# Regrouping the output-projection weight units into convolution and GDN halves, with split loads and an earlier place for the first feed-forward units

A Trainium2 kernel in raw Bass, reviewed for correctness before it was run.

## The reference

~~~python
import math
import jax, jax.numpy as jnp
from jax import lax
import numpy as np
D_MODEL = 1024
BATCH = 1
SEQ = 256
DEPTH = 2
DEC_BATCH = 8
DEC_SEQ = 4
PAST_LEN = 2048
PAGE_SIZE = 128
N_GDN_HEADS = 4
GDN_HEAD_DIM = 128
GDN_WIDTH = N_GDN_HEADS * GDN_HEAD_DIM
GDN_CONV_WIDTH = 4
GDN_CHUNK = 64
CONF_WIDTH = D_MODEL - GDN_WIDTH
CONF_GROUPS = 4
CONF_KERNEL = 31
D_FF_DENSE = 2816
N_EXPERTS = 8
TOP_K = 2
D_FF_EXPERT = 3584
MOE_BLOCK = 128
N_DENSE_LAYERS = (DEPTH + 1) // 2
N_MOE_LAYERS = DEPTH // 2
N_MOD = 6
RMS_EPS = 1e-6
LN_EPS = 1e-5
QKV_WIDTH = 3 * GDN_WIDTH
IN_WIDTH = QKV_WIDTH + GDN_WIDTH + 2 * N_GDN_HEADS + 2 * CONF_WIDTH
kernel_name = "hybrid_gdn_conformer_adaln_moe_step"
def rms_norm(x, g):
    xf = x.astype(jnp.float32)
    y = xf * lax.rsqrt(jnp.mean(xf * xf, axis=-1, keepdims=True) + RMS_EPS)
    return (y * g.astype(jnp.float32)).astype(x.dtype)
def l2_normalize(x):
    return x * lax.rsqrt(jnp.sum(x * x, axis=-1, keepdims=True) + 1e-6)
def causal_depthwise_conv(x, buf, w):
    width = w.shape[0]
    xp = jnp.concatenate([buf.astype(x.dtype), x], axis=1)
    y = lax.conv_general_dilated(xp, w[:, None, :].astype(x.dtype), window_strides=(1,), padding="VALID",
                                 dimension_numbers=("NWC", "WIO", "NWC"), feature_group_count=x.shape[-1])
    return y, xp[:, xp.shape[1] - (width - 1):]
def gated_delta_rule(q, k, v, g, beta, s0):
    bsz, seq, nh, dk = q.shape
    dv = v.shape[-1]
    c = math.gcd(seq, GDN_CHUNK)
    n = seq // c
    def chunks(t):
        t = t.reshape((bsz, n, c, nh) + t.shape[3:])
        return jnp.moveaxis(t, 3, 1)
    q, k, v, g, beta = chunks(q), chunks(k), chunks(v), chunks(g), chunks(beta)
    gc = jnp.cumsum(g, axis=-1)
    incl = jnp.tril(jnp.ones((c, c), dtype=bool))
    strict = jnp.tril(jnp.ones((c, c), dtype=bool), -1)
    decay = jnp.exp(jnp.where(incl, gc[..., :, None] - gc[..., None, :], -jnp.inf))
    kb = k * beta[..., None]
    a_mat = jnp.where(strict, jnp.einsum("bhnid,bhnjd->bhnij", kb, k) * decay, 0.0)
    eye = jnp.eye(c, dtype=q.dtype)
    t_inv = lax.linalg.triangular_solve(eye + a_mat, jnp.broadcast_to(eye, a_mat.shape),
                                        left_side=True, lower=True, unit_diagonal=True)
    u = jnp.einsum("bhnij,bhnjd->bhnid", t_inv, v * beta[..., None])
    w = jnp.einsum("bhnij,bhnjd->bhnid", t_inv, kb * jnp.exp(gc)[..., None])
    qk = jnp.where(incl, jnp.einsum("bhnid,bhnjd->bhnij", q, k) * decay, 0.0)
    q_dec = q * jnp.exp(gc)[..., None]
    k_dec = k * jnp.exp(gc[..., -1:] - gc)[..., None]
    g_last = jnp.exp(gc[..., -1])
    def step(s, inp):
        w_n, u_n, qd_n, kd_n, qk_n, gl_n = inp
        v_new = u_n - jnp.einsum("bhik,bhkv->bhiv", w_n, s)
        o_n = jnp.einsum("bhik,bhkv->bhiv", qd_n, s) + jnp.einsum("bhij,bhjv->bhiv", qk_n, v_new)
        s = s * gl_n[..., None, None] + jnp.einsum("bhik,bhiv->bhkv", kd_n, v_new)
        return s, o_n
    xs = tuple(jnp.moveaxis(t, 2, 0) for t in (w, u, q_dec, k_dec, qk, g_last))
    s_final, o = lax.scan(step, s0, xs)
    o = jnp.moveaxis(o, 0, 2).reshape(bsz, nh, seq, dv)
    return jnp.moveaxis(o, 1, 2), s_final
def gdn_mixer(qkv_in, z, b_raw, a_raw, conv_buf, s0, w_conv, a_log, dt_bias, g_out):
    bsz, seq, _ = qkv_in.shape
    f32 = jnp.float32
    qkv, new_buf = causal_depthwise_conv(qkv_in, conv_buf, w_conv)
    qkv = jax.nn.silu(qkv.astype(f32)).reshape(bsz, seq, 3, N_GDN_HEADS, GDN_HEAD_DIM)
    q = l2_normalize(qkv[:, :, 0]) * (GDN_HEAD_DIM ** -0.5)
    k = l2_normalize(qkv[:, :, 1])
    v = qkv[:, :, 2]
    beta = jax.nn.sigmoid(b_raw.astype(f32))
    g = -jnp.exp(a_log.astype(f32)) * jax.nn.softplus(a_raw.astype(f32) + dt_bias.astype(f32))
    o, s = gated_delta_rule(q, k, v, g, beta, s0.astype(f32))
    o = rms_norm(o, g_out) * jax.nn.silu(z.astype(f32).reshape(bsz, seq, N_GDN_HEADS, GDN_HEAD_DIM))
    return o.reshape(bsz, seq, GDN_WIDTH).astype(qkv_in.dtype), new_buf, s.astype(s0.dtype)
def conformer_conv(u, gate, buf, w_dw, b_dw, g_ln, b_ln):
    bsz, seq, _ = u.shape
    h = u * jax.nn.sigmoid(gate)
    y, new_buf = causal_depthwise_conv(h, buf, w_dw)
    y = (y + b_dw).astype(jnp.float32).reshape(bsz, seq, CONF_GROUPS, CONF_WIDTH // CONF_GROUPS)
    mu = jnp.mean(y, axis=-1, keepdims=True)
    var = jnp.mean(jnp.square(y - mu), axis=-1, keepdims=True)
    y = ((y - mu) * lax.rsqrt(var + LN_EPS)).reshape(bsz, seq, CONF_WIDTH) * g_ln.astype(jnp.float32) + b_ln.astype(jnp.float32)
    return jax.nn.silu(y).astype(u.dtype), new_buf
def swiglu(x, wg, wu, wd):
    return (jax.nn.silu(x @ wg) * (x @ wu)) @ wd
def moe_swiglu(h, w_r, b_r, wg, wu, wd):
    n_tok, dm = h.shape
    logits = h.astype(jnp.float32) @ w_r.astype(jnp.float32) + b_r.astype(jnp.float32)
    probs = jax.nn.softmax(logits, axis=-1)
    top_p, top_e = lax.top_k(probs, TOP_K)
    top_p = top_p / jnp.sum(top_p, axis=-1, keepdims=True)
    n_asg = n_tok * TOP_K
    flat_e = top_e.reshape(n_asg)
    flat_p = top_p.reshape(n_asg)
    flat_tok = jnp.arange(n_asg, dtype=jnp.int32) // TOP_K
    order = jnp.argsort(flat_e)
    se, stok, sp = flat_e[order], flat_tok[order], flat_p[order]
    counts = jnp.bincount(flat_e, length=N_EXPERTS)
    padded = (counts + MOE_BLOCK - 1) // MOE_BLOCK * MOE_BLOCK
    pad_end = jnp.cumsum(padded)
    pad_start = pad_end - padded
    start = jnp.cumsum(counts) - counts
    dest = pad_start[se] + jnp.arange(n_asg) - start[se]
    n_blocks = (n_asg + MOE_BLOCK - 1) // MOE_BLOCK + N_EXPERTS
    n_slots = n_blocks * MOE_BLOCK
    slot_tok = jnp.full((n_slots,), n_tok, jnp.int32).at[dest].set(stok)
    block_e = jnp.minimum(jnp.searchsorted(pad_end, jnp.arange(n_blocks) * MOE_BLOCK, side="right"), N_EXPERTS - 1)
    h_pad = jnp.concatenate([h, jnp.zeros((1, dm), h.dtype)], axis=0)
    xb = h_pad[slot_tok].reshape(n_blocks, MOE_BLOCK, dm)
    def expert_block(args):
        xblk, e = args
        return swiglu(xblk, wg[e], wu[e], wd[e])
    yb = lax.map(expert_block, (xb, block_e)).reshape(n_slots, dm)
    contrib = yb[dest] * sp[:, None].astype(h.dtype)
    return jax.ops.segment_sum(contrib, stok, num_segments=n_tok)
def decoder_trunk(x, c, gdn_conv0, gdn_state0, conf_conv0, params):
    (w_ada, b_ada, g_norm1, g_norm2, w_in, w_gdn_conv, a_log, dt_bias, g_gdn_out,
     w_conf_dw, b_conf_dw, g_conf_ln, b_conf_ln, w_out,
     w_ff_gate, w_ff_up, w_ff_down, w_router, b_router, w_exp_gate, w_exp_up, w_exp_down, g_final) = params
    bsz, seq, _ = x.shape
    o1 = QKV_WIDTH
    o2 = o1 + GDN_WIDTH
    o3 = o2 + N_GDN_HEADS
    o4 = o3 + N_GDN_HEADS
    o5 = o4 + CONF_WIDTH
    new_s, new_conv, new_conf = [], [], []
    for layer in range(DEPTH):
        mod = (jax.nn.silu(c) @ w_ada[layer] + b_ada[layer])[:, None, :]
        shift1, scale1, gate1, shift2, scale2, gate2 = jnp.split(mod, N_MOD, axis=-1)
        h = rms_norm(x, g_norm1[layer]) * (1 + scale1) + shift1
        proj = h @ w_in[layer]
        qkv_in, z, b_raw, a_raw, glu_u, glu_g = jnp.split(proj, [o1, o2, o3, o4, o5], axis=-1)
        o_a, buf_a, s_a = gdn_mixer(qkv_in, z, b_raw, a_raw, gdn_conv0[layer], gdn_state0[layer],
                                    w_gdn_conv[layer], a_log[layer], dt_bias[layer], g_gdn_out[layer])
        o_b, buf_b = conformer_conv(glu_u, glu_g, conf_conv0[layer], w_conf_dw[layer], b_conf_dw[layer],
                                    g_conf_ln[layer], b_conf_ln[layer])
        x = x + gate1 * (jnp.concatenate([o_a, o_b], axis=-1) @ w_out[layer])
        h = rms_norm(x, g_norm2[layer]) * (1 + scale2) + shift2
        idx = layer // 2
        if layer % 2 == 0:
            f = swiglu(h, w_ff_gate[idx], w_ff_up[idx], w_ff_down[idx])
        else:
            f = moe_swiglu(h.reshape(bsz * seq, D_MODEL), w_router[idx], b_router[idx],
                           w_exp_gate[idx], w_exp_up[idx], w_exp_down[idx]).reshape(bsz, seq, D_MODEL)
        x = x + gate2 * f
        new_s.append(s_a)
        new_conv.append(buf_a)
        new_conf.append(buf_b)
    return rms_norm(x, g_final), jnp.stack(new_s), jnp.stack(new_conv), jnp.stack(new_conf)
def setup_inputs(seed: int = 0) -> dict:
    key = jax.random.key(seed)
    ks = jax.random.split(key, 32)
    f32 = jnp.float32
    D = D_MODEL
    def nrm(i, shape, scale):
        return jax.random.normal(ks[i], shape, f32) * scale
    dt = jnp.exp(jax.random.uniform(ks[14], (DEPTH, N_GDN_HEADS), f32, math.log(1e-3), math.log(1e-1)))
    return {
        "x_prompt": nrm(0, (BATCH, SEQ, D), 1.0),
        "x_sample": nrm(1, (DEC_BATCH, DEC_SEQ, D), 1.0),
        "c_prompt": nrm(2, (BATCH, D), 1.0),
        "c_sample": nrm(3, (DEC_BATCH, D), 1.0),
        "state_gdn": nrm(4, (DEPTH, DEC_BATCH, N_GDN_HEADS, GDN_HEAD_DIM, GDN_HEAD_DIM), 0.1),
        "state_gdn_conv": nrm(5, (DEPTH, DEC_BATCH, GDN_CONV_WIDTH - 1, QKV_WIDTH), 1.0),
        "state_conf_conv": nrm(6, (DEPTH, DEC_BATCH, CONF_KERNEL - 1, CONF_WIDTH), 0.5),
        "w_ada": nrm(7, (DEPTH, D, N_MOD * D), 0.5 * D ** -0.5),
        "b_ada": nrm(8, (DEPTH, N_MOD * D), 0.01),
        "g_norm1": 1.0 + nrm(9, (DEPTH, D), 0.01),
        "g_norm2": 1.0 + nrm(10, (DEPTH, D), 0.01),
        "w_in": nrm(11, (DEPTH, D, IN_WIDTH), D ** -0.5),
        "w_gdn_conv": nrm(12, (DEPTH, GDN_CONV_WIDTH, QKV_WIDTH), GDN_CONV_WIDTH ** -0.5),
        "a_log": jnp.log(jax.random.uniform(ks[13], (DEPTH, N_GDN_HEADS), f32, 1.0, 16.0)),
        "dt_bias": dt + jnp.log(-jnp.expm1(-dt)),
        "g_gdn_out": 1.0 + nrm(15, (DEPTH, GDN_HEAD_DIM), 0.01),
        "w_conf_dw": nrm(16, (DEPTH, CONF_KERNEL, CONF_WIDTH), CONF_KERNEL ** -0.5),
        "b_conf_dw": nrm(17, (DEPTH, CONF_WIDTH), 0.01),
        "g_conf_ln": 1.0 + nrm(18, (DEPTH, CONF_WIDTH), 0.01),
        "b_conf_ln": nrm(19, (DEPTH, CONF_WIDTH), 0.01),
        "w_out": nrm(20, (DEPTH, D, D), D ** -0.5),
        "w_ff_gate": nrm(21, (N_DENSE_LAYERS, D, D_FF_DENSE), D ** -0.5),
        "w_ff_up": nrm(22, (N_DENSE_LAYERS, D, D_FF_DENSE), D ** -0.5),
        "w_ff_down": nrm(23, (N_DENSE_LAYERS, D_FF_DENSE, D), D_FF_DENSE ** -0.5),
        "w_router": nrm(24, (N_MOE_LAYERS, D, N_EXPERTS), D ** -0.5),
        "b_router": nrm(25, (N_MOE_LAYERS, N_EXPERTS), 0.01),
        "w_exp_gate": nrm(26, (N_MOE_LAYERS, N_EXPERTS, D, D_FF_EXPERT), D ** -0.5),
        "w_exp_up": nrm(27, (N_MOE_LAYERS, N_EXPERTS, D, D_FF_EXPERT), D ** -0.5),
        "w_exp_down": nrm(28, (N_MOE_LAYERS, N_EXPERTS, D_FF_EXPERT, D), D_FF_EXPERT ** -0.5),
        "g_final": 1.0 + nrm(29, (D,), 0.01),
    }
def reference(x_prompt, x_sample, c_prompt, c_sample, state_gdn, state_gdn_conv, state_conf_conv,
              w_ada, b_ada, g_norm1, g_norm2, w_in, w_gdn_conv, a_log, dt_bias, g_gdn_out,
              w_conf_dw, b_conf_dw, g_conf_ln, b_conf_ln, w_out,
              w_ff_gate, w_ff_up, w_ff_down, w_router, b_router, w_exp_gate, w_exp_up, w_exp_down, g_final):
    params = (w_ada, b_ada, g_norm1, g_norm2, w_in, w_gdn_conv, a_log, dt_bias, g_gdn_out,
              w_conf_dw, b_conf_dw, g_conf_ln, b_conf_ln, w_out,
              w_ff_gate, w_ff_up, w_ff_down, w_router, b_router, w_exp_gate, w_exp_up, w_exp_down, g_final)
    bsz = x_prompt.shape[0]
    dt = x_prompt.dtype
    zero_s = jnp.zeros((DEPTH, bsz, N_GDN_HEADS, GDN_HEAD_DIM, GDN_HEAD_DIM), dt)
    zero_conv = jnp.zeros((DEPTH, bsz, GDN_CONV_WIDTH - 1, QKV_WIDTH), dt)
    zero_conf = jnp.zeros((DEPTH, bsz, CONF_KERNEL - 1, CONF_WIDTH), dt)
    y_prompt, s_p, conv_p, conf_p = decoder_trunk(x_prompt, c_prompt, zero_conv, zero_s, zero_conf, params)
    y_sample, s_s, conv_s, conf_s = decoder_trunk(x_sample, c_sample, state_gdn_conv, state_gdn,
                                                  state_conf_conv, params)
    return (y_prompt, y_sample, s_p, conv_p, conf_p, s_s, conv_s, conf_s)
_drawn_inputs = setup_inputs
def setup_inputs(seed=0):
    import zlib
    import numpy as np
    out = dict(_drawn_inputs(seed))
    spreads = {}
    factors = {'g_norm1': 3.609,
     'g_norm2': 5.345,
     'g_gdn_out': 3.754,
     'b_conf_dw': 6.306,
     'g_conf_ln': 8.0,
     'b_conf_ln': 7.801,
     'g_final': 5.842}
    for name, (base, spread) in spreads.items():
        noise = np.random.default_rng([zlib.crc32(name.encode()), seed]).standard_normal(out[name].shape)
        drawn = base * np.exp(spread * noise) if base else spread * noise
        out[name] = __import__('jax').numpy.asarray(drawn.astype(out[name].dtype))
    for name, factor in factors.items():
        out[name] = (out[name] * factor).astype(out[name].dtype)
    return out
~~~

## The kernel before

This version passed the check below.

Parts that the change does not touch are left out, as marked.

~~~python
from contextlib import ExitStack
import numpy as np
import concourse.bass as bass
from concourse import mybir
F32 = mybir.dt.float32
F32R = mybir.dt.float32r
I32 = mybir.dt.int32
ACT = mybir.ActivationFunctionType
ALU = mybir.AluOpType
AX = mybir.AxisListType
P = 128
D = 1024
KD = D // P
DEPTH = 2
TP, NB, TD = 256, 8, 4
TS = NB * TD
T = TP + TS
NC_ = 1 + NB
H = 4
QKV_T = 3 * H
CW = 4
CK = 31
CT = 4
MODS = 6
FT = 2816 // P
NE = 8
FC = 3584 // 512
QPAD = TP + CW - 1 + NB * (TD + CW - 1)
CPAD = TP + CK - 1 + NB * (TD + CK - 1)
QSAMP, QSEG = TP + CW - 1, TD + CW - 1
CSAMP, CSEG = TP + CK - 1, TD + CK - 1
QOUT = QPAD - (CW - 1)
UNIT = 2048
NRAW, NSPLIT, LEAD = 6, 3, 2
N_ADA, N_IN, N_OUT, N_UP, N_DOWN = 24, 12, 4, FT, FT * KD // 16
PER_EXPERT = FC * 6
M_ADA = N_ADA // 2
M_FIRST = 2 * KD // 4
ADA_HEAD = [(0, m) for m in range(M_FIRST)]
ADA_BEHIND = [dict(enumerate([(0, m) for m in range(M_FIRST, M_ADA)], 1)), dict(enumerate([(1, m) for m in range(8, M_ADA)], 2))]
ADA_NORM = {1: [(1, m) for m in range(M_FIRST)], 2: [(1, m) for m in range(M_FIRST, 8)]}
SPLIT_IN = [range(1, 8), range(1, 7)]
def ada_pair_keys(l, m):
    return [("ada", l, 2 * m + half) for half in range(2)]
SEQUENCE = sum((ada_pair_keys(*p) for p in ADA_HEAD), [])
for _l in range(DEPTH):
    for _i in range(N_IN):
        SEQUENCE.append(("in", _l, _i))
        if _i in ADA_BEHIND[_l]:
            SEQUENCE += ada_pair_keys(*ADA_BEHIND[_l][_i])
    SEQUENCE += [("out", _l, _i) for _i in range(N_OUT)]
    if _l == 0:
        SEQUENCE += [("up", 0, _i) for _i in range(LEAD)] + sum((ada_pair_keys(*p) for p in ADA_NORM[1]), [])
        SEQUENCE += [("up", 0, _i) for _i in range(LEAD, N_UP)] + [("down", 0, _i) for _i in range(N_DOWN)]
        SEQUENCE += sum((ada_pair_keys(*p) for p in ADA_NORM[2]), [])
LANDS = {key: u for u, key in enumerate(SEQUENCE)}
U_MOE = len(SEQUENCE)
N_UNITS = U_MOE + NE * PER_EXPERT
STORED = [("ada", l, v) for l in range(DEPTH) for v in range(N_ADA)]
STORED += [(_kind, l, i) for l in range(DEPTH) for _kind, _n in (("in", N_IN), ("out", N_OUT)) for i in range(_n)]
STORED += [("up", 0, i) for i in range(N_UP)] + [("down", 0, i) for i in range(N_DOWN)]
STORED_AT = {key: n for n, key in enumerate(STORED)}
U_OUT = [STORED_AT["out", l, 0] for l in range(DEPTH)]
U_UP, U_DOWN = STORED_AT["up", 0, 0], STORED_AT["down", 0, 0]
def is_split(key):
    return key[0] in ("up", "down") or key[0] == "in" and key[2] in SPLIT_IN[key[1]]
SPLIT_UNITS = [u for u, key in enumerate(SEQUENCE) if is_split(key)]
SPLIT_AT = {u: n for n, u in enumerate(SPLIT_UNITS)}
ADA_AT = {u: n for n, u in enumerate(u for u, key in enumerate(SEQUENCE) if key[0] == "ada")}
OUT_AT = {LANDS["out", l, i]: N_OUT * l + i for l in range(DEPTH) for i in range(N_OUT)}
IN_AT = {u: n for n, u in enumerate(u for u, key in enumerate(SEQUENCE) if key[0] == "in" and not is_split(key))}
S_UP, S_DOWN, S_MOE = SPLIT_AT[LANDS["up", 0, 0]], SPLIT_AT[LANDS["down", 0, 0]], len(SPLIT_UNITS)
S_AFTER = [S_UP, S_MOE]
MOE_SHIFT = U_MOE - S_MOE
def unit_of(s):
    return SPLIT_UNITS[s] if s < S_MOE else s + MOE_SHIFT
def in_unit(l, i):
    return STORED_AT["in", l, i]
def ada_unit_of(l, v):
    return STORED_AT["ada", l, v]
def in_split(l, i):
    return SPLIT_AT[LANDS["in", l, i]]
COL_Z, COL_B, COL_U, COL_G = 1536, 2048, 2056, 2568
I_QKV, I_Z = CT, CT + QKV_T // 2
CONF_UNITS = tuple(range(CT))
_conf = [[COL_U + c * P, COL_G + c * P] for c in range(CT)]
IN_COLS = sum(_conf, []) + [m * P for m in range(QKV_T)] + [COL_Z + h * P for h in range(H)]
COLUMNS_IN = 316
N_CONV = QKV_T // 2
TAPS_IN = [[0, 0, 25, 8, 16, 8, 17, 13, 9, 4, 8, 5, 5, 6], [0, 0, 24, 8, 16, 13, 11, 10, 14, 3, 8, 6, 5, 6]]
SUMS_IN = {3: 0, 5: 1, 7: 2, 11: 3}
SCATTER_AT = range(1, 17, 2)
GATED_AT = range(18, 34, 2)
GATHER_AT = (18, 21, 24, 27, 30)
def expert_units():
    order = []
    for c in range(FC):
# ... lines 98 to 107 left out
_sizes = []
for _l in range(DEPTH):
    _sizes += [(f"b_ada{_l}", MODS * KD), (f"g1{_l}", KD), (f"g2{_l}", KD), (f"wq{_l}", QKV_T * CW),
               (f"wc{_l}", CT * CK), (f"bc{_l}", CT), (f"gln{_l}", CT), (f"bln{_l}", CT), (f"gout{_l}", 1),
               (f"wab{_l}", KD * 8), (f"alog{_l}", 12), (f"dt{_l}", 12)]
_sizes += [("wr", KD * NE), ("br", 3 * NE), ("gf", KD)]
PCOL, NPAR = columns(_sizes)
FAR = 30000.0
LOG_EXP = "natural_log_exp_and_others"
LEVELS = [2, 4, 8, 16, 32, 64]
CCOL, NCONST = columns(
    [("ones", P), ("comb", NC_), ("eps6", 1), ("eps5", 1), ("epsq", 1), ("one", 1), ("ident", P), ("tri", P), ("after", P), ("m1l", P), ("m1t", P)]
    + [(f"mt{s}", P) for s in LEVELS] + [("outA", P), ("outQ", P), ("outAS", TS), ("outQS", TS)]
    + [("before", P), ("iota", P), ("triS", P), ("afterS", P), ("seqp", NB),
       ("ipart", 1), ("valid", 1),
       ("rank", 3 * NE), ("eye8", NE + 1)])
C_HEAD = CCOL["ident"][0]
def constants():
# ... lines 126 to 140 left out
    put("outQ", np.where(i <= j, FAR, -FAR))
    put("before", i < j)
    put("iota", np.broadcast_to(j, (P, P)))
    same = (i // TD == j // TD) & (i < TS) & (j < TS)
# ... lines 145 to 156 left out
    put("rank", np.broadcast_to(NE - np.tile(np.arange(NE), 3)[None, :], (P, 3 * NE)))
    put("eye8", np.eye(NE))
    return c
class Steps:
    def __init__(self, eng, sem, at=0, extra=None):
        self.eng, self.sem, self.n, self.extra = eng, sem, at, extra
    def __call__(self, instruction):
        self.n += 1
        instruction.then_inc(self.sem, 1)
        self.eng.wait_ge(self.sem, self.n if self.extra is None else self.extra + self.n)
def later(value, it=None, per=0):
    return value if it is None else it * per + value
def program(nc, units, x_in, c_in, par_in, const_in, gdn_in, qst_in, cst_in,
            y_out, gdnp_out, gdns_out, qst_out, cst_out):
    ctx = ExitStack()
    with ctx:
        base = (nc.sbuf_base + 63) // 64 * 64
        room = nc.sbuf_usable_end - base - 64
        ctx.enter_context(nc.sbuf_tensor("arena", [P, room // 4], F32))
# ... lines 176 to 178 left out
        def keep(name, cols, dt=F32):
# ... lines 180 to 182 left out
            return at(name, offset, cols, dt)
        raw = [keep(f"raw{i}", UNIT) for i in range(NRAW)]
        whi = [keep(f"whi{i}", UNIT, F32R) for i in range(NSPLIT)]
        wlo = [keep(f"wlo{i}", UNIT, F32R) for i in range(NSPLIT)]
# ... lines 187 to 204 left out
        modrow = [[at(f"modrow{t}_{i}", r0 + o + 2048 * i, 512) for i in range(n)]
                  for t, (o, n) in enumerate(((18432, 3), (27648, 2), (36864, 3)))]
        sqx = [at(f"sqx{n}", r0 + o, KD * T) for n, o in enumerate((9216, 18432, 0, 18432, 36864))]
        qkv = at("qkv", r0 + 36864, QKV_T * T)
        zs = at("zs", r0 + 50688, H * T)
# ... lines 210 to 214 left out
        ksq, qsq = at("ksq", r0, H * TP), at("qsq", r0 + 4096, H * TP)
        krs = [at(f"krs{b}", r0 + o, H * P) for b, o in enumerate((10240, 16384))]
        qrs = [at(f"qrs{b}", r0 + o, H * P) for b, o in enumerate((14336, 8192))]
        ssq, srs = sg[:, 0:2 * H * TS], sg[:, 2 * H * TS:4 * H * TS]
        csq = at("csq", r0 + 84480, CT * T)
# ... lines 220 to 222 left out
        convs += [at(f"conv{i}", r0 + 32256 + 1280 * i, COLUMNS_IN)[:, :] for i in range(2)]
        place_of = [{n: 2048 * (8 * b + i) for i, n in enumerate(names)} for b in range(2)]
        place_of[1].update(AT=32768, dq=34816)
        names.remove("L")
        blk = [{n: at(f"{n}{b}", r0 + place_of[b][n], H * P) for n in names} for b in range(2)]
        blk[0]["L"], blk[1]["L"] = at("L0", r0 + place_of[0]["L"], H * P), ctmp[:, 0:H * P]
        S = at("S", r0 + 78336, H * P)
# ... lines 230 to 233 left out
        small_of = {n: at(f"{n}2", r0 + o + 512 * i, H * TS) for o, names_ in ((0, ("da", "dq", "AT", "L")),
                                                                             (14336, ("LT", "PM", "MT", "er")))
                    for i, n in enumerate(names_)}
        blk.append(small_of)
        gate_room = [blk[0]["MT"], blk[1]["MT"], S]
# ... lines 239 to 262 left out
        ps = ctx.enter_context(nc.psum_tensor("ps", [P, 8, 512], F32))
# ... lines 264 to 272 left out
        m1, m2, rs3, cnt, npf, npf2 = (cut(small, 352 + 8 * i, 8) for i in range(6))
        row_after = cut(small, 402, 1)
        pslot = [cut(small, 400 + i, 1) for i in range(2)]
        stmp = [cut(small, 416, 32), cut(small, 480, 32)]
        def pc(name, lo=0, n=None):
            a, b = PCOL[name]
            return par[:, a + lo:(b if n is None else a + lo + n)]
        def cc(name, rows=P, cols=None):
            a, b = CCOL[name]
            return con[0:rows, a:(b if cols is None else a + cols)]
        def kt(t, n=KD):
            return t[:, :].rearrange("p (k t) -> p k t", k=n)
        x3, hi3, lo3, hf3, sq3 = kt(x), kt(h_hi), kt(h_lo), kt(hf), kt(sq)
        qp3, cp3 = kt(qpad, QKV_T), kt(cpad, CT)
        def seqs(a):
            return a[:, TP:T].rearrange("p (b t) -> p b t", t=TD)
        def per_token(m9):
            return m9[:, :, 1:NC_].unsqueeze(3).to_broadcast([P, m9.shape[1], NB, TD])
        mod3 = [m[:, :].rearrange("p (s k c) -> p s k c", s=MODS, k=KD) for m in mod]
        gain3 = [g[:, :].rearrange("p (k c) -> p k c", k=KD) for g in gain]
        sem = lambda name: ctx.enter_context(nc.semaphore(name))
        raw_in = [sem(f"raw_in{i}") for i in range(NRAW)]
        hi_split = sem("hi_split")
        lo_split = sem("lo_split")
        unit_used, ada_used, out_used, in_used = sem("unit_used"), sem("ada_used"), sem("out_used"), sem("in_used")
        tile_done = sem("tile_done")
        bank_free = [sem(f"bank_free{i}") for i in range(4)]
        con_loaded, par_loaded, x_loaded, c_loaded = sem("con_loaded"), sem("par_loaded"), sem("x_loaded"), sem("c_loaded")
        masks_loaded = sem("masks_loaded")
        tap_prompt, taps_ready, taps_summed = sem("tap_prompt"), sem("taps_ready"), sem("taps_summed")
        dve_step, act_step = sem("dve_step"), sem("act_step")
        cs_ready, cstat_ready, expa_ready = sem("cs_ready"), sem("cstat_ready"), sem("expa_ready")
        row_ready, modT_ready, mod_ready = sem("row_ready"), sem("modT_ready"), sem("mod_ready")
        x_ready, sq_ready, ss_ready, rstd_ready = sem("x_ready"), sem("sq_ready"), sem("ss_ready"), sem("rstd_ready")
        hf_ready, hhi_ready, hlo_ready = sem("hf_ready"), sem("hhi_ready"), sem("hlo_ready")
        pad_ready, ab_done, ab_copied, conv_done = sem("pad_ready"), sem("ab_done"), sem("ab_copied"), sem("conv_done")
        silu_done = sem("silu_done")
        low_ready = sem("low_ready")
        posm_ready = sem("posm_ready")
        router_ready, parts_done, parts_copied = sem("router_ready"), sem("parts_done"), sem("parts_copied")
        moe_added = sem("moe_added")
        conv_first, conv_step = sem("conv_first"), sem("conv_step")
        qsq_ready, qss_ready, qrs_ready, qn_ready = sem("qsq_ready"), sem("qss_ready"), sem("qrs_ready"), sem("qn_ready")
        cmean_done, cent_ready, csq_ready, css_ready = sem("cmean_done"), sem("cent_ready"), sem("csq_ready"), sem("css_ready")
        crs_ready, cn_ready, cy_ready = sem("crs_ready"), sem("cn_ready"), sem("cy_ready")
        zs_ready, beta_ready, abs_ready, sp_ready, g_ready = sem("zs_ready"), sem("beta_ready"), sem("abs_ready"), sem("sp_ready"), sem("g_ready")
        cum_ready, eg_ready, beg_ready = sem("cum_ready"), sem("eg_ready"), sem("beg_ready")
        gb_ready, r_done, mm1_done, er_ready, diff_ready, dexp_ready = (
            sem(n) for n in ("gb_ready", "r_done", "mm1_done", "er_ready", "diff_ready", "dexp_ready"))
        A_ready, qk_ready, at_done, at_copied, linit_ready = (
            sem(n) for n in ("A_ready", "qk_ready", "at_done", "at_copied", "linit_ready"))
        mt_ready, pm_done, pm_copied, q_done, l_ready = (
            sem(n) for n in ("mt_ready", "pm_done", "pm_copied", "q_done", "l_ready"))
        kv_done, kv_ready, w_done, nw_ready, qd_ready = (
            sem(n) for n in ("kv_done", "kv_ready", "w_done", "nw_ready", "qd_ready"))
# ... lines 328 to 332 left out
        osq_ready, oss_ready, ors_ready, o_ready = (
            sem(n) for n in ("osq_ready", "oss_ready", "ors_ready", "o_ready"))
        conf_done, conf_added = sem("conf_done"), sem("conf_added")
        ahi_ready, alo_ready = sem("ahi_ready"), sem("alo_ready")
        pads_in, pads_out, st_out, p_out, y_ready, y_sent = (
# ... lines 338 to 350 left out
        def place(key, bank, unit=None, used=None):
            if unit is None:
                done[0] += 1
            tiles[key] = (bank, uses[bank], (tile_done, done[0]) if unit is None else (used or unit_used, unit + 1))
            uses[bank] += 1
        def place_pairs(phase, first, n, used=None):
            for i in range(n):
                place((phase, i, 0), 2 * (i % 2))
                place((phase, i, 1), 2 * (i % 2) + 1, first + i, used)
        def place_in(l):
            for i in range(N_IN):
                u = LANDS["in", l, i]
                place((("in", l), i, 0), 2 * (i % 2))
                if u in SPLIT_AT:
# ... lines 365 to 371 left out
        def place_conf(l):
            for d, bank in enumerate(CONF_BANKS):
                place(("conf", l, d), bank, KD * l + d, conf_done)
        CONF_BANKS = (1, 1, 3, 1, 3, 1, 3, 1)
        place_in(0)
        place_conf(0)
        place_pairs(("out", 0), N_OUT * 0, N_OUT, out_used)
        place_pairs("up", S_UP, N_UP)
        place_down()
        place_in(1)
        place_conf(1)
        place_pairs(("out", 1), N_OUT * 1, N_OUT, out_used)
        PAIRS_DONE = {}
        _n = len(ADA_HEAD)
        for l in range(DEPTH):
            PAIRS_DONE[l, 0] = _n
            _n += len(ADA_BEHIND[l]) + (len(ADA_NORM[2]) if l else 0)
            PAIRS_DONE[l, 1] = _n
            _n += len(ADA_NORM[1])
        NORM_BANK = [0, 0, 4, 0, 0]
        ADA_NORM_ROWS = {1: (4, 5), 2: (5, 6)}
        uses_at = {l: [tiles[(("in", l), N_IN - 2 + b // 2, b % 2)][1] + 1 for b in range(4)] for l in range(DEPTH)}
        unit_11 = [IN_AT[LANDS["in", l, N_IN - 1]] + 1 for l in range(DEPTH)]
        R_AT, KK_AT, KQ_AT = ((4, 0), (6, 0), (2, 0)), ((5, 0), (7, 0), (2, 128)), ((0, 0), (1, 0), (2, 256))
        AT_AT, PM_AT, Q_AT = ((4, 0), (6, 0), (3, 0)), ((4, 0), (6, 0), (3, 128)), ((5, 0), (7, 0), (3, 256))
        block = ctx.enter_context(nc.Block())
        @block.sync
        def _(sp):
            sp.dma_start(cs[:, :], c_in).then_inc(c_loaded, 16)
            def load(u, index, it=None, per=0, first=False):
                at_ = sp.snap(index * (P * UNIT)) if it is not None else index * (P * UNIT)
                before = u - NRAW
                if not first and before in ADA_AT:
                    sp.wait_ge(ada_used, ADA_AT[before] + 1)
                elif not first and before in IN_AT:
                    sp.wait_ge(in_used, IN_AT[before] + 1)
                elif not first and before in OUT_AT:
                    sp.wait_ge(out_used, OUT_AT[before] + 1)
                elif not first:
                    sp.wait_ge(lo_split, later(SPLIT_AT[before] + 1 if before < U_MOE else before - MOE_SHIFT + 1, it, per))
                src = flat[bass.ds(at_, P * UNIT)].rearrange("(p n) -> p n", p=P)
                sp.dma_start(raw[u % NRAW][:, :], src).then_inc(raw_in[u % NRAW], 16)
            flat = units.rearrange("u p n -> (u p n)")
            stored_at = lambda u: STORED_AT[SEQUENCE[u]] if u < U_MOE else u
            for u in range(NRAW):
                load(u, stored_at(u), first=True)
                if u == 1:
                    sp.dma_start(con[:, 0:C_HEAD], const_in[:, 0:C_HEAD]).then_inc(con_loaded, 16)
                    sp.dma_start(x[:, :], x_in).then_inc(x_loaded, 16)
            for u in range(NRAW, U_MOE + NRAW):
                load(u, stored_at(u))
                if u == 2 * len(ADA_HEAD) - 1:
                    sp.dma_start(par[:, :], par_in).then_inc(par_loaded, 16)
                    sp.dma_start(con[:, C_HEAD:NCONST], const_in[:, C_HEAD:NCONST]).then_inc(masks_loaded, 16)
            sp.wait_ge(npass_ready, 1)
            n_pass = sp.value_load(npass_i[0:1, 0:1], min_val=1, max_val=3)
            with sp.Fori(0, n_pass) as p_:
                with sp.Fori(0, NE) as e_:
                    for k in range(PER_EXPERT):
                        load(U_MOE + NRAW + k, e_ * PER_EXPERT + (U_MOE + NRAW + k), p_ * NE + e_, PER_EXPERT)
            def landed(u):
                return sp.snap(n_pass * (NE * PER_EXPERT // NRAW * 16) + 16 * (u // NRAW + 1))
            sp.wait_ge(raw_in[U_MOE % NRAW], landed(U_MOE))
            sp.wait_ge(y_ready, 1)
            sp.dma_start(y_out[:, 0:KD * T // 2], hf[:, 0:KD * T // 2]).then_inc(y_sent, 16)
            last = landed(U_MOE + 1)
            assert U_MOE % NRAW == NRAW - 1
            for u in range(U_MOE + 1, U_MOE + NRAW):
                sp.wait_ge(raw_in[u % NRAW], last)
            sp.wait_ge(y_ready, 2)
            sp.dma_start(y_out[:, KD * T // 2:], hf[:, KD * T // 2:]).then_inc(y_sent, 16)
            sp.wait_ge(y_sent, 32)
        @block.gpsimd
        def _(pool):
            def heads(t, rows, n):
                return t[0:rows, 0:H * n].rearrange("p (h n) -> p h n", h=H)
            def level_mask(l, b, blk_i, n, q, s):
                pool.wait_ge(at_copied, 3 * l + blk_i + 1)
                if q >= 2 and q < 12:
                    pool.wait_ge(pm_done, 13 * l + q - 1)
                if q == 2:
# ... lines 453 to 457 left out
            for l in range(DEPTH):
# ... lines 459 to 489 left out
                for h in range(H):
                    pool.dma_start(sst[h][:, :], gdn_in[l, h]).then_inc(sst_in, 16)
                for i, s in enumerate(LEVELS):
                    for b in range(2):
                        level_mask(l, b, b, P, 2 * i + b, s)
# ... lines 495 to 511 left out
        def _(act):
            step = Steps(act, act_step)
            def split_hi(s, it=None, per=0):
                u = unit_of(s)
                act.wait_ge(raw_in[u % NRAW], later(16 * (u // NRAW + 1), it, per // NRAW * 16))
                if s >= NSPLIT:
                    act.wait_ge(unit_used, later(s - NSPLIT + 1, it, per))
                act.activation(whi[s % NSPLIT][:, :], raw[u % NRAW][:, :], ACT.Copy).then_inc(hi_split, 1)
            def heads(t, rows, n):
                return t[0:rows, 0:H * n].rearrange("p (h n) -> p h n", h=H)
# ... lines 522 to 528 left out
            def row_copy(l, m, place, bank):
                n = ADA_AT[LANDS["ada", l, 2 * m + 1]]
                act.wait_ge(ada_used, n + 1)
                act.activation(modrow[place][n // 2 % len(modrow[place])][:, :], ps[:, bank, :], ACT.Copy).then_inc(row_ready, 1)
# ... lines 533 to 540 left out
            def norm(n):
# ... lines 542 to 544 left out
                rsqrt(rstd[:, :], ps[:, NORM_BANK[n], 0:T], 1.0 / D, "eps6", rstd_ready)
                for j, pair_ in enumerate(ADA_NORM.get(n, [])[:2]):
                    row_copy(*pair_, 2, ADA_NORM_ROWS[n][j])
            def late_rows(n):
                for j, pair_ in enumerate(ADA_NORM[n][2:]):
                    row_copy(*pair_, 2, ADA_NORM_ROWS[n][j % 2])
            def round_h(n):
                for half in range(2):
                    ks = slice(4 * half, 4 * half + 4)
                    act.wait_ge(hf_ready, 2 * n + half + 1)
                    act.activation(hi3[:, ks], hf3[:, ks], ACT.Copy).then_inc(hhi_ready, 1)
# ... lines 556 to 562 left out
            def project_in(l):
                round_h(2 * l)
                for i in range(LEAD):
                    if i in SPLIT_IN[l]:
                        split_hi(in_split(l, i))
# ... lines 568 to 763 left out
            late_rows(1)
            def up(i, it=None):
                split_hi(S_UP + i + LEAD, it, 6)
                bank, use, (s, v) = tiles[("up", i, 0)]
# ... lines 768 to 834 left out
        def _(dve):
# ... lines 836 to 861 left out
            def norm(n):
# ... lines 863 to 880 left out
                for half in range(2 if n < 3 else 0):
                    ks = slice(4 * half, 4 * half + 4)
                    dve.wait_ge(hhi_ready, 2 * n + half + 1)
                    dve.tensor_tensor(lo3[:, ks], hf3[:, ks], hi3[:, ks].bitcast(F32), ALU.subtract).then_inc(hlo_ready, 1)
            def conf_taps(l, first, end):
                for n in range(first, end):
                    two, j, c = n // (2 * CK), n % (2 * CK) // 2, n % 2
# ... lines 888 to 1009 left out
            def inverse_lower(l, b, blk_i, n):
                wide = lambda name: cc(name, n, n).unsqueeze(1).to_broadcast([n, H, n])
                L = heads(blk[b]["L"], n, n)
# ... lines 1013 to 1015 left out
            def inverse_upper(l, b, blk_i, n):
                wide = lambda name: cc(name, n, n).unsqueeze(1).to_broadcast([n, H, n])
                LT = heads(blk[b]["LT"], n, n)
# ... lines 1019 to 1023 left out
            def inverse_level(l, b, blk_i, n, q, s, final):
# ... lines 1025 to 1030 left out
                L, LT = blk[b]["L"][0:n, 0:H * n], blk[b]["LT"][0:n, 0:H * n]
# ... lines 1032 to 1194 left out
            modulation(1, 0)
            def up(i, it=None):
                split_lo(S_UP + i + LEAD, it, 6)
                gb, gu, _ = tiles[("up", i, 0)]
# ... lines 1199 to 1296 left out
            def gather(g, q, part, bank=7):
# ... lines 1298 to 1302 left out
                elif part == 4:
                    dve.wait_ge(gw_done, g + 1)
                    dve.tensor_copy(pslot[q], ps[:, 7, 0:1])
                    dve.tensor_scalar(pt_sel[q][:, :], ps[:, 7, 8:8 + T], cc("ipart"), None, ALU.is_equal)\
                        .then_inc(ptsel_ready, 1)
            def add_output(at_, d, first):
                dve.wait_ge(scat_done, at_ + d + 1)
                if first:
# ... lines 1311 to 1313 left out
            with dve.Fori(0, n_pass) as p_:
                for part in range(5):
                    gather(p_ * NE, 0, part, part)
                for pair in range(NE // 2):
                    for q in range(2):
# ... lines 1319 to 1324 left out
                        for k, (kind, c, half) in enumerate(expert_units()):
# ... lines 1326 to 1341 left out
                            if k == GATHER_AT[0] - 1 and pair * 2 + q + 1 < NE:
                                select(pair * 2 + (q + 1))
                            if k - 1 in GATHER_AT and pair * 2 + q + 1 < NE:
                                gather(g, 1 - q, GATHER_AT.index(k - 1))
                        dve.wait_ge(facc_added, it * KD + KD)
# ... lines 1347 to 1357 left out
            for half in range(2):
                ks = slice(4 * half, 4 * half + 4)
                sample = lambda t: t[:, ks, TP:T].rearrange("p k (b t) -> p k b t", t=TD)
                tmp = ctmp[:, 4 * TS * half:4 * TS * (half + 1)].rearrange("p (k b t) -> p k b t", k=4, t=TD)
# ... lines 1362 to 1370 left out
            for half in range(2):
                ks = slice(4 * half, 4 * half + 4)
                dve.tensor_tensor(hf3[:, ks], sq3[:, ks], rstd[:, :].unsqueeze(1).to_broadcast([P, 4, T]), ALU.mult)\
                    .then_inc(y_ready, 1)
        @block.tensor
        def _(pe):
# ... lines 1377 to 1386 left out
            def ada_pair(l, m, bank, halves=range(2)):
                cst3 = cstat[:, :].rearrange("p (k c) -> p k c", k=KD)
                for half in halves:
                    u = LANDS["ada", l, 2 * m + half]
                    pe.wait_ge(raw_in[u % NRAW], 16 * (u // NRAW + 1))
                    for k in range(4):
                        last = mm(ps[32 * k:32 * k + 32, bank, :], cst3[:, 4 * half + k], raw[u % NRAW][:, k * 512:(k + 1) * 512],
                                  start=(half == 0), stop=(half == 1))
                    last.then_inc(ada_used, 1)
            def ada_columns(l, m, place):
                n = ADA_AT[LANDS["ada", l, 2 * m + 1]] // 2
                pe.wait_ge(row_ready, n + 1)
                for q in range(4):
# ... lines 1400 to 1402 left out
            def ada_run(pairs, banks, place):
                for n, pair_ in enumerate(pairs):
                    ada_pair(*pair_, banks[n % 2])
                    if n:
# ... lines 1407 to 1421 left out
            def pair(phase, i, u, it=None):
                pe.wait_ge(lo_split, later(u + 1, it, 6))
                for s in range(2):
# ... lines 1425 to 1427 left out
                    for k in range(KD):
                        w = slice((s * KD + k) * P, (s * KD + k + 1) * P)
                        last = three(ps[:, bank, 0:T], whi[u % NSPLIT][:, w], wlo[u % NSPLIT][:, w], hi3[:, k], lo3[:, k],
                                     k == 0, k == KD - 1)
# ... lines 1432 to 1438 left out
            def block_products(l, b, blk_i, n):
                q3 = kt(qkv, QKV_T)
                cols = slice(blk_i * P, blk_i * P + n)
                for h in range(H):
                    mm(bank_heads(KK_AT[blk_i], n, n)[:, h], q3[:, H + h, cols], q3[:, H + h, cols], start=True, stop=True)
# ... lines 1444 to 1461 left out
            def level_q(l, b, blk_i, n, q, s, final):
# ... lines 1463 to 1467 left out
                LT, PM = heads(blk[b]["LT"], n, n), heads(blk[b]["PM"], n, n)
                if not final:
                    for h in range(H):
                        mm(half(bank_heads(Q_AT[blk_i], n, n)[:, h], 0), LT[:, h], half(PM[:, h], 0), start=True, stop=True)
# ... lines 1472 to 1479 left out
            def states_kq(l, h):
# ... lines 1481 to 1484 left out
                for b in range(NB):
                    cols = slice((h * NB + b) * 2 * TD, (h * NB + b + 1) * 2 * TD)
                    last = mm(ps[:, 0, cols], sst[h][:, b * P:(b + 1) * P], wq[:, cols], start=True, stop=True)
                if h == H - 1:
# ... lines 1489 to 1503 left out
                        last = mm(out, heads(blk[1]["PM"], P, P)[:, h], heads(S, P, P)[:, h], start=False, stop=True)
                last.then_inc(vn_done, 1)
            def sample_values(l):
                for h in range(H):
                    mm(ps[TS * h:TS * (h + 1), 4, 2 * P:3 * P], heads(blk[2]["LT"], TS, TS)[:, h], heads(vb[2], TS, P)[:, h],
                       start=True, stop=True)
            def outputs(l, b, n):
                for h in range(H):
                    out = bank_heads(5, P, n)[:, h]
                    if b == 1:
                        mm(out, heads(S, P, P)[:, h], heads(blk[1]["er"], P, P)[:, h], start=True, stop=False)
                    last = mm(out, heads(vn[b], n, P)[:, h], heads(blk[b]["dq"], n, n)[:, h], start=(b != 1), stop=True)
                last.then_inc(o_done, 1)
            def state_rows(l, b, bank):
                for h in range(H):
                    last = mm(bank_heads(bank, P, P)[:, h], heads(kd[b], P, P)[:, h], heads(vn[b], P, P)[:, h],
                              start=True, stop=True)
                last.then_inc(s_done, 1)
            def squares_out(l, b, n):
                pe.wait_ge(osq_ready, 3 * l + b + 1)
                if b:
                    pe.wait_ge(ors_ready, 3 * l + b)
                else:
                    pe.wait_ge(A_ready, 3 * l + 3)
                    pe.wait_ge(qk_ready, 3 * l + 3)
                mm(ps[:, 2, 0:H * n], cc("ones"), osq[b][:, :], start=True, stop=True).then_inc(oss_ready, 1)
            def out_half(l, d, bank, conf):
                u, s = LANDS["out", l, d // 2], d % 2
                pe.wait_ge(raw_in[u % NRAW], 16 * (u // NRAW + 1))
                for k in range(4):
                    w = slice((s * KD + 4 * conf + k) * P, (s * KD + 4 * conf + k + 1) * P)
                    part = kt(yc, CT)[:, k] if conf else kt(oall, H)[:, k]
                    last = mm(ps[:, bank, 0:T], raw[u % NRAW][:, w], part, start=(k == 0), stop=(k == 3))
                return last
            def conf_part(l, d):
                bank, use, _ = tiles["conf", l, d]
                pe.wait_ge(cy_ready, l + 1)
                pe.wait_ge(bank_free[bank], use)
                out_half(l, d, bank, 1).then_inc(conf_done, 1)
            def mixer(l):
                q3, k3, v3 = (kt(qkv, QKV_T)[:, first:first + H] for first in (0, H, 2 * H))
                after2 = cut(small, 84 + 2 * H, H)[0:TS]
                cols = [slice(0, P), slice(P, 2 * P), slice(TP, T)]
                for i in range(len(LEVELS)):
                    for b in range(2):
                        level_pm(l, b, b, P, 2 * i + b)
                    for b in range(2):
                        level_q(l, b, b, P, 2 * i + b, LEVELS[i], i == len(LEVELS) - 1)
                    if i == 0:
                        pe.wait_ge(qsq_ready, 2 * l + 2)
                        pe.wait_ge(bank_free[2], uses_at[l][2])
                        mm(ps[:, 2, 0:2 * H * TS], cc("ones"), ssq, start=True, stop=True).then_inc(qss_ready, 1)
                        pe.wait_ge(taps_summed, CT * l + 2)
                        pe.wait_ge(tap_prompt, CT * CK * l + 2 * CK)
                        pe.wait_ge(qk_ready, 3 * l + 2)
                    if i == 2:
                        pe.wait_ge(taps_summed, CT * (l + 1))
                        pe.wait_ge(tap_prompt, CT * CK * (l + 1))
# ... lines 1562 to 1611 left out
                for h in range(H):
                    mm(ps[TS * h:TS * (h + 1), 4, P:P + 1], cc("ident", TS, TS), after2[:, h:h + 1], start=True, stop=True)
                token_rows(l, 2, TS, ((7, sw3, slice(0, TS)), (0, v3, cols[2])))
                pe.wait_ge(l_ready, 13 * l + 13)
                conf_part(l, 2)
# ... lines 1617 to 1629 left out
            def project_out(l):
                pe.wait_ge(o_ready, l + 1)
                pe.wait_ge(s_ready, 2 * l + 2)
                for i in range(N_OUT):
                    for s in range(2):
                        bank, use, _ = tiles[(("out", l), i, s)]
                        pe.wait_ge(bank_free[bank], use)
                        out_half(l, 2 * i + s, bank, 0).then_inc(out_used if s else tile_done, 1)
                    if i < 2:
                        pe.wait_ge(vx_ready, l + 1)
                        if i:
                            pe.wait_ge(sst_half, l + 1)
                        for h in range(H):
                            rows = slice(TS * h, TS * (h + 1))
                            last = mm(ps[:, 4 + h, :], kd[2][rows, 0:P], vx[rows, i * 512:(i + 1) * 512], start=True, stop=True)
                        last.then_inc(sst_done, 1)
# ... lines 1646 to 1667 left out
            def project_tile(l, i, s):
                u = LANDS["in", l, i]
                bank, use, _ = tiles[(("in", l), i, s)]
                if s == 0:
                    if u in SPLIT_AT:
                        pe.wait_ge(lo_split, SPLIT_AT[u] + 1)
                    else:
                        pe.wait_ge(raw_in[u % NRAW], 16 * (u // NRAW + 1))
                if use:
                    pe.wait_ge(bank_free[bank], use)
                for k in range(KD):
                    if i == 0 and s == 0 and k % 4 == 0:
                        pe.wait_ge(hf_ready, 4 * l + 1 + k // 4)
                    w = slice((s * KD + k) * P, (s * KD + k + 1) * P)
                    if u in SPLIT_AT:
                        n = SPLIT_AT[u] % NSPLIT
                        last = three(ps[:, bank, 0:T], whi[n][:, w], wlo[n][:, w], hi3[:, k], lo3[:, k], k == 0, k == KD - 1)
                    else:
                        last = mm(ps[:, bank, 0:T], raw[u % NRAW][:, w], hf3[:, k], start=(k == 0), stop=(k == KD - 1))
                last.then_inc(tile_done if s == 0 else unit_used if u in SPLIT_AT else in_used, 1)
            def project_in(l):
# ... lines 1689 to 1795 left out
            n_pass = pe.value_load(npass_i[0:1, 0:1], min_val=1, max_val=3)
            def gather(g, e, part, bank=7, first=False):
                if part == 0:
                    if first:
# ... lines 1800 to 1885 left out
def pack_units(w_ada, w_in, w_out, w_gate, w_up, w_down, e_gate, e_up, e_down):
    out = np.empty((N_UNITS + NRAW, P, UNIT), np.float32)
    def column_units(w, first):
        m = w.shape[1] // 512
        out[first] = w.reshape(2, 4, P, m, 512).transpose(3, 0, 2, 1, 4).reshape(2 * m, P, UNIT)
    def tile_units(w, cols, first):
        t = np.stack([w[:, c:c + P] for c in cols])
        t = t.reshape(len(cols) // 2, 2, KD, P, P).transpose(0, 3, 1, 2, 4)
# ... lines 1894 to 1913 left out
def kernel(**inputs):
# ... lines 1915 to 1927 left out
    for l in range(DEPTH):
# ... lines 1929 to 1938 left out
        put(f"alog{l}", np.broadcast_to(np.tile(g["a_log"][l], 3), (P, 12)))
        put(f"dt{l}", np.broadcast_to(np.tile(g["dt_bias"][l], 3), (P, 12)))
    put("wr", np.ascontiguousarray(g["w_router"][0].reshape(KD, P, NE).transpose(1, 0, 2)))
    put("br", np.broadcast_to(np.tile(g["b_router"][0], 3), (P, 3 * NE)))
# ... lines 1943 to 1955 left out
    args = [nc.dram_tensor(k, v.shape, F32, kind="ExternalInput").ap() for k, v in arrays.items()]
    outs = {"y_out": (P, KD * T), "gdnp_out": (DEPTH, P, H * P), "gdns_out": (DEPTH, H, P, NB * P),
            "qst_out": (DEPTH, P, QKV_T * QPAD), "cst_out": (DEPTH, P, CT * CPAD)}
    args += [nc.dram_tensor(k, s, F32, kind="ExternalOutput").ap() for k, s in outs.items()]
# ... lines 1960 to 1963 left out
    c = r["cst_out"].reshape(DEPTH, P, CT, CPAD)
    def rows(a, first, n):
        a = a[..., first:first + n]
        axes = (0, *range(3, a.ndim), 2, 1)
# ... lines 1968 to 1980 left out
~~~

## The change

The output projection reads its weights twice: the convolution half during the mixer and the GDN half in `project_out`. The change packs each raw slot with one kind of half for four output tiles, so the two convolution slots come free as soon as their parts are computed and later weights can be prefetched during the mixer. Each regrouped unit is fetched by two DMAs from the unchanged DRAM layout, the first counted on a new semaphore `out_first` and the second on the slot's `raw_in`. The first `LEAD` up units of layer 0 move ahead of the out units in the stream, so their slots also turn over early.

~~~diff
--- before.py
+++ after.py
@@ -47,11 +47,13 @@
     for _i in range(N_IN):
         SEQUENCE.append(("in", _l, _i))
         if _i in ADA_BEHIND[_l]:
             SEQUENCE += ada_pair_keys(*ADA_BEHIND[_l][_i])
+    if _l == 0:
+        SEQUENCE += [("up", 0, _i) for _i in range(LEAD)]
     SEQUENCE += [("out", _l, _i) for _i in range(N_OUT)]
     if _l == 0:
-        SEQUENCE += [("up", 0, _i) for _i in range(LEAD)] + sum((ada_pair_keys(*p) for p in ADA_NORM[1]), [])
+        SEQUENCE += sum((ada_pair_keys(*p) for p in ADA_NORM[1]), [])
         SEQUENCE += [("up", 0, _i) for _i in range(LEAD, N_UP)] + [("down", 0, _i) for _i in range(N_DOWN)]
         SEQUENCE += sum((ada_pair_keys(*p) for p in ADA_NORM[2]), [])
 LANDS = {key: u for u, key in enumerate(SEQUENCE)}
 U_MOE = len(SEQUENCE)
@@ -66,9 +68,13 @@
     return key[0] in ("up", "down") or key[0] == "in" and key[2] in SPLIT_IN[key[1]]
 SPLIT_UNITS = [u for u, key in enumerate(SEQUENCE) if is_split(key)]
 SPLIT_AT = {u: n for n, u in enumerate(SPLIT_UNITS)}
 ADA_AT = {u: n for n, u in enumerate(u for u, key in enumerate(SEQUENCE) if key[0] == "ada")}
-OUT_AT = {LANDS["out", l, i]: N_OUT * l + i for l in range(DEPTH) for i in range(N_OUT)}
+OUT_CONF, OUT_GDN = range(2), range(2, 4)
+CONF_AT = {LANDS["out", l, i]: KD * l + 4 * (i + 1) for l in range(DEPTH) for i in OUT_CONF}
+OUT_AT = {LANDS["out", l, i]: N_OUT * l + 2 * (i - 1) for l in range(DEPTH) for i in OUT_GDN}
+def out_unit(d, conf):
+    return (OUT_CONF if conf else OUT_GDN)[d // 4]
 IN_AT = {u: n for n, u in enumerate(u for u, key in enumerate(SEQUENCE) if key[0] == "in" and not is_split(key))}
 S_UP, S_DOWN, S_MOE = SPLIT_AT[LANDS["up", 0, 0]], SPLIT_AT[LANDS["down", 0, 0]], len(SPLIT_UNITS)
 S_AFTER = [S_UP, S_MOE]
 MOE_SHIFT = U_MOE - S_MOE
@@ -296,8 +302,9 @@
         lo_split = sem("lo_split")
         unit_used, ada_used, out_used, in_used = sem("unit_used"), sem("ada_used"), sem("out_used"), sem("in_used")
         tile_done = sem("tile_done")
         bank_free = [sem(f"bank_free{i}") for i in range(4)]
+        out_first = sem("out_first")
         con_loaded, par_loaded, x_loaded, c_loaded = sem("con_loaded"), sem("par_loaded"), sem("x_loaded"), sem("c_loaded")
         masks_loaded = sem("masks_loaded")
         tap_prompt, taps_ready, taps_summed = sem("tap_prompt"), sem("taps_ready"), sem("taps_summed")
         dve_step, act_step = sem("dve_step"), sem("act_step")
@@ -404,12 +411,21 @@
                 if not first and before in ADA_AT:
                     sp.wait_ge(ada_used, ADA_AT[before] + 1)
                 elif not first and before in IN_AT:
                     sp.wait_ge(in_used, IN_AT[before] + 1)
+                elif not first and before in CONF_AT:
+                    sp.wait_ge(conf_done, CONF_AT[before])
                 elif not first and before in OUT_AT:
-                    sp.wait_ge(out_used, OUT_AT[before] + 1)
+                    sp.wait_ge(out_used, OUT_AT[before])
                 elif not first:
                     sp.wait_ge(lo_split, later(SPLIT_AT[before] + 1 if before < U_MOE else before - MOE_SHIFT + 1, it, per))
+                if it is None and u < U_MOE and SEQUENCE[u][0] == "out":
+                    _, l, i = SEQUENCE[u]
+                    for j, landed_ in enumerate((out_first, raw_in[u % NRAW])):
+                        half = units[U_OUT[l] + 2 * (i % 2) + j].rearrange("p (s c n) -> p s c n", s=2, c=2)
+                        sp.dma_start(raw[u % NRAW][:, 1024 * j:1024 * (j + 1)].rearrange("p (s n) -> p s n", s=2),
+                                     half[:, :, 1 if i in OUT_CONF else 0]).then_inc(landed_, 16)
+                    return
                 src = flat[bass.ds(at_, P * UNIT)].rearrange("(p n) -> p n", p=P)
                 sp.dma_start(raw[u % NRAW][:, :], src).then_inc(raw_in[u % NRAW], 16)
             flat = units.rearrange("u p n -> (u p n)")
             stored_at = lambda u: STORED_AT[SEQUENCE[u]] if u < U_MOE else u
@@ -1527,12 +1543,13 @@
                     pe.wait_ge(A_ready, 3 * l + 3)
                     pe.wait_ge(qk_ready, 3 * l + 3)
                 mm(ps[:, 2, 0:H * n], cc("ones"), osq[b][:, :], start=True, stop=True).then_inc(oss_ready, 1)
             def out_half(l, d, bank, conf):
-                u, s = LANDS["out", l, d // 2], d % 2
+                u = LANDS["out", l, out_unit(d, conf)]
+                pe.wait_ge(out_first, 16 * (N_OUT * l + out_unit(d, conf) + 1))
                 pe.wait_ge(raw_in[u % NRAW], 16 * (u // NRAW + 1))
                 for k in range(4):
-                    w = slice((s * KD + 4 * conf + k) * P, (s * KD + 4 * conf + k + 1) * P)
+                    w = slice((d % 4 * 4 + k) * P, (d % 4 * 4 + k + 1) * P)
                     part = kt(yc, CT)[:, k] if conf else kt(oall, H)[:, k]
                     last = mm(ps[:, bank, 0:T], raw[u % NRAW][:, w], part, start=(k == 0), stop=(k == 3))
                 return last
             def conf_part(l, d):
~~~

## The check

The check is the build for the chip, then a run in the instruction-level simulator with its race detector on. The run must end, and the outputs must be finite and agree with the reference within bounds. The ways it can end:

A. it passes
B. a data race: two accesses to the same memory (SBUF, PSUM or DRAM) that nothing orders, a PSUM bank conflict among them
C. a semaphore race: a wait that different increments can meet, or an increment or clear that is not ordered with a wait and can change what the wait sees
D. deadlock or hang: instructions wait on each other for ever, whether the build finds the cycle, the simulator stops, or the run times out
E. NaN or inf turns up in an output or on the way
F. wrong values: finite, but they differ from the reference by more than the check allows
G. a read of memory that was never written or still holds another tile's data, or an access out of bounds
H. the build refuses the kernel: no space, an operand or instruction that the hardware rules do not allow, or a check of the builder such as low-precision accumulation
I. the chip stops the program with an error

## The review, before the run

**Stream positions.** Layer 0 has 8 head ada units, 12 in units and 16 ada units, so u=0..35. Then up0 and up1 are 36 and 37, out0..3 are 38..41 (slots 2..5), and ada starts at 42. Layer 1's out units are 109..112. `U_MOE` is 113, and 113 % 6 = 5, so the assert holds. Out units are not split, so `SPLIT_AT`, `S_UP`, `IN_AT` and `ADA_AT` keep their numbers.

**Layout.** The old column was `(s*KD + 4*conf + k)*P` in stored unit d//2. The source view `"p (s c n) -> p s c n"` with c=1 for conf gives [P, 2, 512]. It lands at 1024*j + 512*s, and d%4 = 2j+s, so `(d % 4 * 4 + k) * P` is right. Stored unit `2*(i%2)+j` equals d//2. Shapes match and the dtype is unchanged.

**Slot release.** Conf parts are tracked in order d=0..7.
- `CONF_AT` gives 4 and 8, then 12 and 16, which are the last readers of out0 and out1.
- `out_used` rises once per i in `project_out`. Unit 2 is finished after i=1 (2), unit 3 after i=3 (4), and layer 1 gives 6 and 8.
- The new `OUT_AT` has these values and the `+ 1` is gone. This is safe.

**`raw_in`.** Only the j=1 DMA increments it, so each unit still adds 16 per slot and `16 * (u // NRAW + 1)` holds. The next load of a slot waits for the consumer, so one increment is outstanding per semaphore.

**`out_first`.** This is the place that deserves the least trust. One semaphore receives +16 from each of the eight first-half DMAs. PE waits at intermediate values: `pe.wait_ge(out_first, 16 * (N_OUT * l + out_unit(d, conf) + 1))`, that is 16, 32, 48, 64 in layer 0.

SP issues out0 after ada unit 32 is used, out1 after in9 (u=33), out2 after in10 and out3 after in11. Those waits concern PE's use of older slots; none says that out0's first half has landed. PE first touches an out unit in `conf_part`, after all the in tiles. All four first-half DMAs can therefore be in flight before the wait for 16 is met.

The Trainium skill's DMA page says that up to 16 engines each post their own +1, that completion is not FIFO per issuing engine, and that two DMAs in flight must not share a semaphore with an intermediate wait. Sixteen can be eight engines of out0 plus eight of out1, and PE would then read unlanded columns of `raw[2][:, 0:1024]`. The following `raw_in` wait counts only the j=1 half. The wait for 64 (and 128) is unambiguous. The existing code keeps one `raw_in` per slot and separate `par_loaded` and `masks_loaded`, which avoids this pattern.

**Deadlock from the moved up units.** Load 42 now waits for up0's `lo_split`, and 43 for up1's. That would hang if ACT or DVE split up0 only after `norm(1)`, whose row copies need ada 42..45. The split site is not shown. `S_AFTER = [S_UP, S_MOE]` is indexed by layer, which suggests a layer-generic routine ahead of the norm. Up0 itself needs only in8 used and up1 only an ada unit. Conf parts need no load beyond 41. A hang is unlikely.

**MoE entry.** Loads 115..118 wait on `conf_done` 12 and 16 and on `out_used` 6 and 8. Dynamic loads have u ≥ `U_MOE`, so they skip the new branch.

**PSUM and numerics.** Banks, `bank_free` uses and accumulation groups are unchanged, and the products are summed in the same order.

Chances: A 0.17, B 0.07, C 0.63, D 0.08, E 0.01, F 0.01, G 0.01, H 0.02, I 0.00.

Forecast: C

## The result

The version failed with a semaphore race.

~~~text
SemaphoreRace: PE (I-9744) waits for semaphore $117 out_first >= 16, which can be met by SP (I-251) (incremented it to 16) and also by SP (I-260) (incremented it to 64): on hardware the wait may pass after either.
~~~

## The repair

A later version passed the same check. Against the failing version:

~~~diff
--- before.py
+++ after.py
@@ -297,19 +297,19 @@
         mod3 = [m[:, :].rearrange("p (s k c) -> p s k c", s=MODS, k=KD) for m in mod]
         gain3 = [g[:, :].rearrange("p (k c) -> p k c", k=KD) for g in gain]
         sem = lambda name: ctx.enter_context(nc.semaphore(name))
         raw_in = [sem(f"raw_in{i}") for i in range(NRAW)]
         hi_split = sem("hi_split")
         lo_split = sem("lo_split")
         unit_used, ada_used, out_used, in_used = sem("unit_used"), sem("ada_used"), sem("out_used"), sem("in_used")
         tile_done = sem("tile_done")
         bank_free = [sem(f"bank_free{i}") for i in range(4)]
-        out_first = sem("out_first")
+        out_first = [sem(f"out_first{i}") for i in range(N_OUT)]
         con_loaded, par_loaded, x_loaded, c_loaded = sem("con_loaded"), sem("par_loaded"), sem("x_loaded"), sem("c_loaded")
         masks_loaded = sem("masks_loaded")
         tap_prompt, taps_ready, taps_summed = sem("tap_prompt"), sem("taps_ready"), sem("taps_summed")
         dve_step, act_step = sem("dve_step"), sem("act_step")
         cs_ready, cstat_ready, expa_ready = sem("cs_ready"), sem("cstat_ready"), sem("expa_ready")
         row_ready, modT_ready, mod_ready = sem("row_ready"), sem("modT_ready"), sem("mod_ready")
         x_ready, sq_ready, ss_ready, rstd_ready = sem("x_ready"), sem("sq_ready"), sem("ss_ready"), sem("rstd_ready")
         hf_ready, hhi_ready, hlo_ready = sem("hf_ready"), sem("hhi_ready"), sem("hlo_ready")
         pad_ready, ab_done, ab_copied, conv_done = sem("pad_ready"), sem("ab_done"), sem("ab_copied"), sem("conv_done")
@@ -414,19 +414,19 @@
                     sp.wait_ge(in_used, IN_AT[before] + 1)
                 elif not first and before in CONF_AT:
                     sp.wait_ge(conf_done, CONF_AT[before])
                 elif not first and before in OUT_AT:
                     sp.wait_ge(out_used, OUT_AT[before])
                 elif not first:
                     sp.wait_ge(lo_split, later(SPLIT_AT[before] + 1 if before < U_MOE else before - MOE_SHIFT + 1, it, per))
                 if it is None and u < U_MOE and SEQUENCE[u][0] == "out":
                     _, l, i = SEQUENCE[u]
-                    for j, landed_ in enumerate((out_first, raw_in[u % NRAW])):
+                    for j, landed_ in enumerate((out_first[i], raw_in[u % NRAW])):
                         half = units[U_OUT[l] + 2 * (i % 2) + j].rearrange("p (s c n) -> p s c n", s=2, c=2)
                         sp.dma_start(raw[u % NRAW][:, 1024 * j:1024 * (j + 1)].rearrange("p (s n) -> p s n", s=2),
                                      half[:, :, 1 if i in OUT_CONF else 0]).then_inc(landed_, 16)
                     return
                 src = flat[bass.ds(at_, P * UNIT)].rearrange("(p n) -> p n", p=P)
                 sp.dma_start(raw[u % NRAW][:, :], src).then_inc(raw_in[u % NRAW], 16)
             flat = units.rearrange("u p n -> (u p n)")
             stored_at = lambda u: STORED_AT[SEQUENCE[u]] if u < U_MOE else u
             for u in range(NRAW):
@@ -1539,19 +1539,19 @@
                 pe.wait_ge(osq_ready, 3 * l + b + 1)
                 if b:
                     pe.wait_ge(ors_ready, 3 * l + b)
                 else:
                     pe.wait_ge(A_ready, 3 * l + 3)
                     pe.wait_ge(qk_ready, 3 * l + 3)
                 mm(ps[:, 2, 0:H * n], cc("ones"), osq[b][:, :], start=True, stop=True).then_inc(oss_ready, 1)
             def out_half(l, d, bank, conf):
                 u = LANDS["out", l, out_unit(d, conf)]
-                pe.wait_ge(out_first, 16 * (N_OUT * l + out_unit(d, conf) + 1))
+                pe.wait_ge(out_first[out_unit(d, conf)], 16 * (l + 1))
                 pe.wait_ge(raw_in[u % NRAW], 16 * (u // NRAW + 1))
                 for k in range(4):
                     w = slice((d % 4 * 4 + k) * P, (d % 4 * 4 + k + 1) * P)
                     part = kt(yc, CT)[:, k] if conf else kt(oall, H)[:, k]
                     last = mm(ps[:, bank, 0:T], raw[u % NRAW][:, w], part, start=(k == 0), stop=(k == 3))
                 return last
             def conf_part(l, d):
                 bank, use, _ = tiles["conf", l, d]
                 pe.wait_ge(cy_ready, l + 1)
~~~

## Why

**The fault.** The change splits each out unit's load into two DMAs. The pair of semaphores is chosen by `enumerate((out_first, raw_in[u % NRAW]))`. The second half goes to the slot's own `raw_in`. The first half of every out unit goes to the single semaphore `out_first`. PE then waits at a running total: `pe.wait_ge(out_first, 16 * (N_OUT * l + out_unit(d, conf) + 1))`. In layer 0 these values are 16 for out0, 32 for out1, 48 for out2 and 64 for out3.

An intermediate total identifies a particular load only if the loads complete in the order of issue, or if the next one is not issued until the wait has passed. Neither holds.

**What SP waits for.** Layer 0's out units are u = 38 to 41. SP's waits before them concern the units six places earlier:
- out0 waits for ada unit 32.
- out1, out2 and out3 wait for in9, in10 and in11 (u = 33, 34, 35), all of them unsplit and so on `in_used`.

Each of these is PE finishing with an older tenant of a slot. None says that an earlier first half has landed, and none depends on PE having passed a wait on `out_first`. All four first halves can therefore be in flight before PE's wait for 16 is met.

**The message.** The instruction numbers fit this count. One out load emits a wait and two DMAs, so the four first halves stand three instructions apart. Counting from I-251 gives I-254, I-257 and I-260. The tool names I-251 (to 16) and I-260 (to 64), which are the first halves of out0 and out3. If out3's half completes first, the counter reaches 16 while out0's half is still on its way. PE's wait for `raw[2][:, 0:1024]` would then have passed too early. The next wait, on `raw_in`, does not count this half, because only the j = 1 DMA increments it.

**The repair.** `out_first = [sem(f"out_first{i}") for i in range(N_OUT)]` gives each of the four out units its own semaphore. The load increments `out_first[i]`, and PE waits on `out_first[out_unit(d, conf)]` for `16 * (l + 1)`. Each semaphore now receives one DMA per layer, so 16 can only mean layer 0's load and 32 layer 1's.

Layer 1's load cannot stand in for layer 0's. Its out units are u = 109 to 112. Before reaching them the in-order SP must pass load 95, which waits on `in_used` for in0 of layer 1 (u = 89). PE increments that only in its layer 1 input projection. The PE code that joins the layers is left out, but the repaired version passed the same check.

All three changed places belong to the repair: the declaration, the increment and the wait. It is a cure and not a silencing, because after the wait the particular data PE reads has landed. The layout, the slot release through `CONF_AT` and `OUT_AT`, and the move of the first up units stayed as they were and passed.

**Not settled.** The message does not say which `out_half` call issued I-9744; every one that reads out0 of layer 0 waits for 16. It also does not show how often the bad order would occur in time.

## On a chip

The wait on `out_first` can pass early on a chip: the Trainium skill's "DMA: Bandwidth & Descriptors" page says that up to 16 engines each post their own +1, that completion is not FIFO per issuing engine, and that a wait on a semaphore shared by DMAs in flight was seen to pass with data still stale. Whether PE would then read stale data in this kernel is not shown. The same page says that an engine's +1 lands only after that engine's earlier writes, and that the number of engines follows from the slowest dimension, here 128 partitions for both halves, so 16 engines for each. The full `raw_in` count of the j = 1 half, which is issued second, would then cover the j = 0 half too. Where such cover is missing, PE would multiply by whatever the slot held before and give wrong values without an error.

## The review in hindsight

The review was right in both place and letter. The deciding step was to ask what SP's waits before each out load really order. It listed them unit by unit, found that "Those waits concern PE's use of older slots; none says that out0's first half has landed", and concluded that all four first halves can be in flight before the wait for 16. It then checked the neighbouring wait and saw that only the j = 1 half is counted on `raw_in`.

Comparing `out_first` with the existing `raw_in`, which has one semaphore per slot and one load outstanding on each, also separated the faulty pattern from the safe one that looks similar. Its statement that PE would read unlanded columns goes further than the message, which shows only that the wait is ambiguous.

## What to carry to other kernels

When one load is split into several DMAs, or a new completion semaphore is added, count how many DMAs on that semaphore can be in flight when each wait is reached. If more than one can, a total that counts some of those in flight and leaves out others does not say which data has landed, even though one engine issued them in order. Where a wait has to tell one outstanding load from another, give each its own semaphore, and check that the wait before its next use follows the consumer's wait for the last one. A wait that frees a buffer for an older tenant does not order the new loads among themselves.
